# Two-layer encoder with window, latent and grouped attention and gated output

A Trainium2 kernel in Tile, and a series of changes to it. Each change is traced through the code, then its result is given.

The kernel runs two layers over a 1024 by 1024 input, each with projections, three kinds of attention heads (a, b and c), Silu gates and an output product added to the residual. Most large fp32 operands are split into an F32R high part and a low part, and TensorE sums three products in PSUM where one would do in full precision. The attention work is a table of schedule slots: `put(s, f, pri)` files a step, and `slot` issues the steps of one slot by priority, so slot numbers and priorities give the order of the code. Tiles come from tags with a fixed buffer count, such as 28 for `U`, 6 for `H` and 4 PSUM banks for `T`. Tile orders each access against the accesses written before it, and ScalarE keeps the written order by `manual_schedule`.

## The inputs

The reference program's inputs, by name, type and shape:

~~~text
x: float32 [1, 1024, 1024]
norm_g: float32 [2, 1024]
w_in: float32 [2, 1024, 2848]
a_q_norm_g: float32 [2, 64]
a_k_norm_g: float32 [2, 64]
b_q_lat_norm_g: float32 [2, 256]
b_kv_lat_norm_g: float32 [2, 128]
w_b_q_up: float32 [2, 256, 576]
w_b_kv_up: float32 [2, 128, 768]
b_q_norm_g: float32 [2, 96]
b_k_norm_g: float32 [2, 96]
c_q_norm_g: float32 [2, 64]
c_k_norm_g: float32 [2, 64]
w_out: float32 [2, 1024, 1024]
~~~

## The kernel

This version passes the check below. Parts that the changes do not touch are left out, as marked.

~~~python
import math
from contextlib import ExitStack
import concourse.bass as bass
import concourse.tile as tile
from concourse import mybir
from concourse._compat import with_exitstack
F32 = mybir.dt.float32
F32R = mybir.dt.float32r
I32 = mybir.dt.int32
AF = mybir.ActivationFunctionType
ALU = mybir.AluOpType
AX = mybir.AxisListType
P = 128
SEQ = 1024
NCH = SEQ // P
DEPTH = 2
EPS = 1e-6
RSQRT_SEED = 0x5F3759DF
BQK = 96
AH, BH, CH = 4, 6, 6
N_U = 28
EARLY = {2: (2, 3), 3: (2, 3), 4: (2, 3), 5: (2, 3, 4), 6: (2, 3, 4), 7: (2, 3, 4)}
def late(m):
    e = EARLY.get(m, ())
    n = e[0] if e else 4
    return tuple(range(n)), tuple(k for k in range(n, 8) if k not in e)
@with_exitstack
def hybrid_encoder(
    ctx: ExitStack,
    tc: tile.TileContext,
    x_t, norm_g, w_lat, w_v, w_a, w_c, w_g, w_q_up, w_kv_up, w_out,
    a_g, lat_g, b_g, c_g,
    ident_in, order_in, cosc_in, sinc_in, cosb_in, sinb_in, bias_in,
    out_t,
):
    nc = tc.nc
    V, G, A, T = nc.vector, nc.gpsimd, nc.scalar, nc.tensor
    cp = ctx.enter_context(tc.tile_pool(name="consts", bufs=1))
    sp = ctx.enter_context(tc.tile_pool(name="work", bufs=1))
    pp = ctx.enter_context(tc.tile_pool(name="psum", bufs=2, space=bass.MemoryType.PSUM))
    dp = ctx.enter_context(tc.tile_pool(name="scratch", bufs=1, space=bass.MemoryType.DRAM))
    ctx.enter_context(tc.manual_schedule(engines={mybir.EngineType.Activation}))
    uid = [0]
    def nm(s):
        uid[0] += 1
        return f"{s}_{uid[0]}"
    def U(dt=F32, shape=(P, SEQ)):
        return sp.tile(list(shape), dt, tag="U", name=nm("u"), bufs=N_U)
    def QB(dt=F32, shape=(P, 1152)):
        return sp.tile(list(shape), dt, tag="QB", name=nm("qb"), bufs=8)
    def H(dt=F32, shape=(P, 512)):
        return sp.tile(list(shape), dt, tag="H", name=nm("h"), bufs=6)
    def WR(dt=F32, shape=(P, 512)):
        return sp.tile(list(shape), dt, tag="Wr", name=nm("wr"), bufs=3)
    def WH(shape=(P, 512)):
        return sp.tile(list(shape), F32R, tag="Wh", name=nm("wh"), bufs=4)
    def WL(shape=(P, 512)):
        return sp.tile(list(shape), F32R, tag="Wl", name=nm("wl"), bufs=4)
    def SM(n, tag="sm", bufs=1, dt=F32):
        return sp.tile([P, n], dt, tag=tag, name=nm(tag), bufs=bufs)
    def PS():
        return pp.tile([P, 1024], F32, tag="S", name=nm("S"), bufs=2)
    def PT():
        return pp.tile([P, 512], F32, tag="T", name=nm("T"), bufs=4)
    def PA():
        return pp.tile([P, 512], F32, tag="T", name=nm("acc"), bufs=4)
    def f32(ap):
        return ap.bitcast(F32)
    ident = cp.tile([P, P], F32, name="ident")
    ones = cp.tile([P, P], F32, name="ones")
    V.memset(ones, 1.0)
    pick3 = cp.tile([P, 3], F32, name="pick3")
    V.memset(pick3, 0.0)
    for i, (a, b) in enumerate(((0, 64), (64, 96), (96, 128))):
        V.memset(pick3[a:b, i:i + 1], 1.0)
    cosc = cp.tile([P, NCH, 64], F32, name="cosc")
    sinc = cp.tile([P, NCH, 64], F32, name="sinc")
    cosb = cp.tile([P, NCH, 32], F32, name="cosb")
    sinb = cp.tile([P, NCH, 32], F32, name="sinb")
    def load_tables():
        nc.sync.dma_start(ident, ident_in)
        nc.sync.dma_start(cosb, cosb_in)
        nc.sync.dma_start(sinb, sinb_in)
        nc.sync.dma_start(cosc, cosc_in)
        nc.sync.dma_start(sinc, sinc_in)
# ... lines 86 to 96 left out
    def head_factors(ss, reps, n, r, r2, tag):
        m = NCH * reps
        t = SM(m, tag + "t", 1)
        if r is None:
            V.tensor_scalar(t, ss, 1.0 / n, EPS, ALU.mult, ALU.add)
            return rsqrt(t, m, tag)
        tv = t.rearrange("p (c h) -> p c h", h=reps)
        V.tensor_tensor(tv, ss.rearrange("p (c h) -> p c h", h=reps),
                        r2.unsqueeze(2).to_broadcast([P, NCH, reps]), ALU.mult)
        V.tensor_scalar(t, t, 1.0 / n, EPS, ALU.mult, ALU.add)
        y = rsqrt(t, m, tag)
        yv = y.rearrange("p (c h) -> p c h", h=reps)
        V.tensor_tensor(yv, yv, r.unsqueeze(2).to_broadcast([P, NCH, reps]), ALU.mult)
        return y
    flip = [0]
    def split(raw, hi, lo, eng=None):
        A.activation(hi, raw, AF.Copy)
        if eng is None:
            flip[0] ^= 1
            eng = V if flip[0] else G
        eng.tensor_tensor(lo, raw, f32(hi), ALU.subtract)
    class Stream:
        def __init__(self):
            self.todo, self.ready = [], []
        def add(self, src, shape, wide=False, eng=None):
            self.todo.append((src, shape, wide, eng))
        def fetch(self, depth):
            while self.todo and self.todo[0] and len(self.ready) < depth:
                src, shape, wide, eng = self.todo.pop(0)
                n = math.prod(shape[1:])
                raw = WR()[:, :n]
                if wide:
                    both = QB(F32R)
                    hi, lo = both[:, :n], both[:, n:2 * n]
                else:
                    hi, lo = WH()[:, :n], WL()[:, :n]
                view = raw
                if len(shape) == 3:
                    view = raw.rearrange("p (k c) -> p k c", c=shape[2])
                nc.sync.dma_start(view, src)
                split(raw, hi, lo, eng)
                self.ready.append((hi, lo))
        def hold(self):
            self.todo.append(None)
        def go_on(self):
            assert self.todo.pop(0) is None
        def next(self, depth=3):
            self.fetch(1)
            piece = self.ready.pop(0)
            self.fetch(depth)
            return piece
    ws = Stream()
    def x_prepare(k, x32, g_sb, xh, xl, parts=(slice(0, SEQ),)):
        hi, lo = U(F32R), U(F32R)
        for s in parts:
            A.activation(hi[:, s], x32[:, s], AF.Copy, scale=g_sb[:, k:k + 1])
            V.scalar_tensor_tensor(lo[:, s], x32[:, s], g_sb[:, k:k + 1], f32(hi[:, s]), ALU.mult, ALU.subtract)
        xh.append(hi)
        xl.append(lo)
    def x_square(k, x32, ss):
        if k == 0:
            A.activation(ss, x32, AF.Square)
        else:
            sq = QB()[:, :SEQ]
            A.activation(sq, x32, AF.Square)
            G.tensor_tensor(ss, ss, sq, ALU.add)
    def banks8():
        t0, t1, a0, a1 = PT(), PT(), PA(), PA()
        s0, s1 = PS(), PS()
        return [t0, t1, a0, a1, s0[:, :512], s0[:, 512:], s1[:, :512], s1[:, 512:]]
    def project(n, xh, xl, before=None, depth=3):
        bk = banks8()
        for k in range(8):
            if before is not None:
                before(k)
            wh, wl = ws.next(depth)
            for c in range(NCH):
                o = bk[c][:, :n]
                s = slice(c * P, (c + 1) * P)
                T.matmul(o, xh[k][:, s], wh, start=(k == 0), stop=False)
                T.matmul(o, xl[k][:, s], wh, start=False, stop=False)
                T.matmul(o, xh[k][:, s], wl, start=False, stop=(k == 7))
        return bk
    x_scr = dp.tile([SEQ, SEQ], F32, name="x_scr")
    def load_gains(l):
        g = {}
        g["x"] = sp.tile([P, 8], F32, tag="gx", name=nm("gx"), bufs=2)
        nc.sync.dma_start(g["x"], norm_g[l])
        return g
    def load_gains2(l, g):
        g["lat"] = sp.tile([P, 3], F32, tag="glat", name=nm("glat"), bufs=1)
        nc.sync.dma_start(g["lat"], lat_g[l])
        ga = g["a2"] = sp.tile([P, 2], F32, tag="ga", name=nm("ga"), bufs=1)
        for half in range(2):
            nc.sync.dma_start(ga[64 * half:64 * half + 64, :], a_g[l].rearrange("t d -> d t"))
        gb = g["b2"] = sp.tile([P, 2], F32, tag="gb", name=nm("gb"), bufs=1)
        V.memset(gb, 1.0)
        nc.sync.dma_start(gb[0:64, :], b_g[l, :, 0:64].rearrange("t d -> d t"))
        gpe = sp.tile([P, 2, 32], F32, tag="gpe", name=nm("gpe"), bufs=1)
# ... lines 196 to 199 left out
    def make_gains2(g):
        ga, gb, gc2 = g["a2"], g["b2"], g["c2"]
        gaq = sp.tile([P, 1], F32, tag="gaq", name=nm("gaq"), bufs=1)
        V.tensor_scalar(gaq, ga[:, 0:1], 0.125, None, ALU.mult)
        g["aq"], g["ak"] = gaq, ga[:, 1:2]
        gbq = sp.tile([P, 1], F32, tag="gbq", name=nm("gbq"), bufs=1)
        V.tensor_scalar(gbq, gb[:, 0:1], BQK ** -0.5, None, ALU.mult)
        g["bq"], g["bk"] = gbq, gb[:, 1:2]
        gc = sp.tile([P, 8, 64], F32, tag="gc", name=nm("gc"), bufs=1)
# ... lines 209 to 212 left out
    WARM, SK = 12, 3
    MV = 2
    LS, UL = (2, 3, 4), (3, 4, 5)
    stores = []
    def later(f):
        stores.append(f)
    def flush(keep=2):
        while len(stores) > keep:
            stores.pop(0)()
    def layer(l, xh, xl, ss, g, bg_x):
        qk_a = dp.tile([2, 4, P, SEQ], F32, name=nm("qk_a"))
        qc_a = dp.tile([2, 2, P, SEQ], F32, name=nm("qc_a"))
        qk_c = dp.tile([2, 4, P, SEQ], F32, name=nm("qk_c"))
        va = dp.tile([SEQ, AH, P], F32, name=nm("va"))
        vw = dp.tile([SEQ, AH, P], F32, name=nm("vw"))
        vc = dp.tile([SEQ, 2, P], F32, name=nm("vc"))
        vb = dp.tile([SEQ, BH, P], F32, name=nm("vb"))
        x_part = dp.tile([SEQ, SEQ], F32, name=nm("x_part"))
        gates = dp.tile([8, P, SEQ], F32, name=nm("gates"))
# ... lines 232 to 234 left out
        for k in range(8):
            if bg_x is not None:
                bg_x(k)
            wh, wl = ws.next(3)
            if k == 4:
                load_gains2(l, g)
            if k == 5 and l == 0:
                load_tables()
            if k == 7:
                make_gains2(g)
            order = [(m, half) for m in range(3) for half in range(2)]
            if k == 0 and l == 0:
                order.sort(key=lambda e: e[1])
            for m, half in order:
                w = slice(m * P, m * P + P)
                o = bk[m][half]
                s = slice(half * 512, half * 512 + 512)
                T.matmul(o, wh[:, w], xh[k][:, s], start=(k == 0), stop=False)
                T.matmul(o, wh[:, w], xl[k][:, s], start=False, stop=False)
                T.matmul(o, wl[:, w], xh[k][:, s], start=False, stop=(k == 7))
        latr = [U() for _ in range(3)]
        for m in range(3):
# ... lines 257 to 265 left out
        def fold(src, n, out):
            A.activation(tmp[0:n], src[n:2 * n], AF.Copy)
            V.tensor_tensor(out, src[0:n], tmp[0:n], ALU.add)
        def lat_fold():
            fold(lsq[0], 64, pack[0:64])
            for src, out in ((lsq[2], pack[64:96]), (ss, pack[96:128])):
                fold(src, 64, src[0:64])
                fold(src, 32, out)
        lat_h, lat_l = [], []
        def lat_split(m):
            hi, lo = U(F32R), U(F32R)
            gg = g["lat"][:, m:m + 1]
            A.activation(hi, latr[m], AF.Copy, scale=gg)
            V.scalar_tensor_tensor(lo, latr[m], gg, f32(hi), ALU.mult, ALU.subtract)
            lat_h.append(hi)
            lat_l.append(lo)
# ... lines 282 to 285 left out
        def lat_stats():
            o = bkv[7][:, NV:NV + 24]
            for c in range(NCH):
                T.matmul(o[:, 3 * c:3 * c + 3], pack[:, c * P:(c + 1) * P], pick3, start=False, stop=(c == 7),
                         skip_group_check=True)
            st = SM(24, "lst")
            V.tensor_copy(st.rearrange("p (t c) -> p t c", t=3), o.rearrange("p (c t) -> p t c", t=3))
            lf["st"] = st
# ... lines 294 to 319 left out
        NV = 416
        def v_mm(c, k, w):
            wh, wl = w
            o = bkv[c][:, :NV]
            s = slice(c * P, (c + 1) * P)
            T.matmul(o, xh[k][:, s], wh, start=(k == 0), stop=False)
            T.matmul(o, xl[k][:, s], wh, start=False, stop=False)
            T.matmul(o, xh[k][:, s], wl, start=False, stop=(k == 7))
# ... lines 328 to 340 left out
        kpe = sp.tile([P, NCH, 32], F32, tag="kpe", name=nm("kpe"), bufs=1)
# ... lines 342 to 390 left out
        credit = [0.0]
        def run(us, turns=True):
            credit[0] += us
            i = 0
# ... lines 395 to 404 left out
        def task(cost, f, on_pe=False):
            tasks.append((cost, f, on_pe))
# ... lines 407 to 409 left out
        def b_stat(t, c):
            raw = (qraw, kraw)[t][c // 2][:, c % 2, :]
            sq = U()[:, :576]
            A.activation(sq, raw, AF.Square)
            V.tensor_reduce(ssb4[:, t, c, :], sq.rearrange("p (h d) -> p h d", d=BQK), op=ALU.add, axis=AX.X)
        def b_factor():
            t = SM(2 * NCH * BH, "bt")
            V.tensor_scalar(t, ssb, 1.0 / BQK, EPS, ALU.mult, ALU.add)
            bf["f"] = rsqrt(t, 2 * NCH * BH, "fb").rearrange("p (t c h) -> p t c h", t=2, h=BH)
        def b_norm(t, j):
            raw = (qraw, kraw)[t][j]
            v = raw.rearrange("p c (h d) -> p (c h) d", d=BQK)
            f = bf["f"][:, t, 2 * j:2 * j + 2, :].rearrange("p c h -> p (c h)")
            (G if t else V).tensor_tensor(v, v, f.unsqueeze(2).to_broadcast([P, 2 * BH, BQK]), ALU.mult)
# ... lines 424 to 450 left out
        def evac_raw(bk):
            tiles = []
            for c in range(NCH):
                if c % 2 == 0:
                    tiles.append(U(F32, (P, 2, 512)))
                A.activation(tiles[-1][:, c % 2, :], bk[c], AF.Copy)
            return tiles
# ... lines 458 to 490 left out
        def hd_stat(raw, dst, j):
            sq = U()
            A.activation(sq, raw[j].rearrange("p c n -> p (c n)"), AF.Square)
            V.tensor_reduce(dst[:, 16 * j:16 * j + 16], sq.rearrange("p (h d) -> p h d", d=64), op=ALU.add, axis=AX.X)
# ... lines 495 to 497 left out
        def c_factor():
            cf["f"] = head_factors(ssc, 8, 64, r, r2, "fa")
        def c_norm(j):
            v = craw[j].rearrange("p c (h d) -> p (c h) d", d=64)
            V.tensor_tensor(v, v, cf["f"][:, 16 * j:16 * j + 16].unsqueeze(2).to_broadcast([P, 16, 64]), ALU.mult)
            G.tensor_tensor(craw[j], craw[j],
                            g["c"].rearrange("p h d -> p (h d)").unsqueeze(1).to_broadcast([P, 2, 512]), ALU.mult)
# ... lines 505 to 529 left out
        def a_factor():
            af["f"] = head_factors(ssa, 8, 64, r, r2, "fa")
        def a_norm(j):
            v = araw[j].rearrange("p c (h d) -> p (c h) d", d=64)
            V.tensor_tensor(v, v, af["f"][:, 16 * j:16 * j + 16].unsqueeze(2).to_broadcast([P, 16, 64]), ALU.mult)
# ... lines 535 to 543 left out
        def spread_r():
            ps = PS()
            for c in range(NCH):
                d = H()[:, :P]
                V.tensor_scalar(d, ident, r[:, c:c + 1], None, ALU.mult)
                T.matmul(ps[:, c * P:(c + 1) * P], ones, d, start=True, stop=True)
            A.activation(r_bc, ps, AF.Copy)
# ... lines 551 to 581 left out
        QT, KT, VT, TAB = {}, {}, {}, {}
# ... lines 583 to 598 left out
        LO, HI = slice(0, 64), slice(64, 128)
# ... lines 600 to 609 left out
        def k_load(src, hd, first):
            n = hd[1]
            rows = slice(64 * (n % 2), 64 * (n % 2) + 64)
            KT[hd] = [(QB(F32R)[:, :SEQ] if hd[0] == "a" else U(F32R)) for _ in range(2)]
            for i in range(2):
                for half in (LO, HI):
                    nc.sync.dma_start(f32(KT[hd][i][half, :]), src[i, first + n // 2, rows, :])
        def v_load(src, hd):
            kind, h = hd
            t = (QB if kind == "c" else U)(F32R)[:, :SEQ].rearrange("p (c e) -> p c e", e=P)
            VT[hd] = t
            nc.sync.dma_start(f32(t), src[:, h, :].rearrange("(c p) e -> p c e", p=P))
        def v_block(hd, j):
            kind, h = hd
            return VT[hd if kind == "b" else ("c", h // 3)][:, j, :]
# ... lines 625 to 642 left out
        def soft(hd, c):
            ps, nmax = Sx.pop((hd, c))
            p = U()
            den = SM(1, "den", 6)
            A.activation(p, ps, AF.Exp, bias=nmax, accum_out=den)
            Pt[hd, c] = (p, den)
        def norm(hd, c):
            p, den = Pt[hd, c]
            rec = SM(1, "rec", 6)
            V.reciprocal(rec, den)
            G.tensor_scalar(p, p, rec, 1.0, ALU.mult, ALU.mult)
        accs, PTs = {}, {}
        def split_pt(ps):
            ph, pl = WH(), WL()
            A.activation(ph, ps, AF.Copy)
            V.tensor_tensor(pl, ps, f32(ph), ALU.subtract)
            return ph, pl
# ... lines 660 to 667 left out
        def tv_v(hd, half, j):
# ... lines 669 to 673 left out
            T.matmul(acc, w, ph, start=(j == 0), stop=False)
            T.matmul(acc, w, pl, start=False, stop=(j == 7))
        def feat(hd):
            kind, h = hd
            n = h + {"a": 0, "b": AH, "c": AH + BH}[kind]
            return n // 2, n % 2
        def gate_load(fc):
            gt = U()
            nc.sync.dma_start(gt, gates[fc])
            pairs[fc] = [U(), gt]
        def fin_gate(fc, half):
            y, gt = pairs[fc]
            w = slice(half * 512, half * 512 + 512)
            if fc < AH // 2:
                yv = y.rearrange("p (r i) -> p i r", r=4)[:, P * half:P * half + P, :]
                gv = gt[:, w].rearrange("p (i r) -> p i r", r=4)
                G.tensor_tensor(gv, yv, gv, ALU.mult)
                return
            (V if fc == 7 else G).tensor_tensor(y[:, w], y[:, w], gt[:, w], ALU.mult)
        def fin_split(fc, half):
            y, gt = pairs[fc]
            if fc < AH // 2:
                y = gt
            w = slice(half * 512, half * 512 + 512)
            if half == 0:
                yh[fc], yl[fc] = U(F32R), U(F32R)
            else:
                pairs.pop(fc)
            if fc in HI_POOL:
                G.tensor_scalar(yh[fc][:, w], y[:, w], 1.0, 1.0, ALU.mult, ALU.mult)
            else:
                A.activation(yh[fc][:, w], y[:, w], AF.Copy)
            (V if fc == 7 else G).tensor_tensor(yl[fc][:, w], y[:, w], f32(yh[fc][:, w]), ALU.subtract)
        def tv_end(hd, half):
            acc = accs.pop((hd, half))
            fc, par = feat(hd)
            if fc not in pairs:
                gate_load(fc)
            rows = slice(64 * par, 64 * par + 64)
            y = pairs[fc][0]
            out = y[rows, half * 512:half * 512 + 512]
            t1 = H()
            A.activation(t1[rows], acc[HI], AF.Copy)
            if hd in ADD_DVE:
                V.tensor_tensor(out, acc[LO], t1[rows], ALU.add)
                return
            t0 = H()
            A.activation(t0[rows], acc[LO], AF.Copy)
            G.tensor_tensor(out, t0[rows], t1[rows], ALU.add)
        Vs, Vcl, Sa, Pa, Xa, Xe = {}, {}, {}, {}, {}, {}
        order = sp.tile([P, 264], F32, tag="gc", name=nm("order"), bufs=1)
# ... lines 725 to 736 left out
        def a_load_tab(h):
            tab = sp.tile([P, 768], F32, tag="tab", name=nm("tab"), bufs=2)
            nc.sync.dma_start(tab, bias_in[h])
            TAB[h] = tab
        def a_win(n):
            k0 = 128 * n - 64
            return k0, (64 if n == 0 else 0), (192 if n == 7 else 256)
        def a_s(h, m):
            if m == 0:
                Xa[h] = sp.tile([P, 2, 24], F32, tag="st", name=nm("st"), bufs=3)
# ... lines 747 to 750 left out
            for n in (2 * m, 2 * m + 1):
# ... lines 752 to 754 left out
                ks = [k.rearrange("p (r x i) -> p x r i", r=4, i=16)[:, (k0 + a) // 64:(k0 + b) // 64]
                      for k in (kh, kl)]
                T.matmul(o[:, a:b], qt, ks[0], start=True, stop=False)
                T.matmul(o[:, a:b], qt, ks[1], start=False, stop=True)
                c0 = 256 * m + 128 * (n % 2)
                qs = qc[:, c0:c0 + 128]
                ks = [k[:, 256 * m:256 * m + 256] for k in (kh, kl)]
                T.matmul(o[:, 256:512], qs, ks[0], start=True, stop=False)
                T.matmul(o[:, 256:512], qs, ks[1], start=False, stop=True)
            nmx = Xa[h][:, 0]
            tab = TAB[h]
# ... lines 766 to 782 left out
        def a_x1(h):
            st = Xa[h]
            z = SM(64, "z", 1)
            V.tensor_tensor(z.rearrange("p (t c b) -> p t c b", t=2, b=4),
                            st[:, :, 16:24].unsqueeze(3).to_broadcast([P, 2, 8, 4]),
                            pick[:, 0:1, :].unsqueeze(1).to_broadcast([P, 2, 8, 4]), ALU.mult)
            Xe[h] = z
        def a_x1p(h):
            z = Xe[h]
            ps = Xe[h] = PT()
            T.matmul(ps[:, 0:64], perm[:, 0, :], z, start=True, stop=True)
        def a_x2(h):
            st = Xa[h]
# ... lines 796 to 808 left out
        def a_x3(h):
            A.activation(Xe[h], Xe[h], AF.Exp)
# ... lines 811 to 825 left out
        def a_x4p(h):
            sc, z = Xa[h]
            ps = PT()
            T.matmul(ps[:, 0:32], perm[:, 1, :], z[:, 0:32], start=True, stop=True)
            Xa[h] = [sc, ps]
        def a_x5(h):
# ... lines 832 to 838 left out
        def a_norm_w(h, n):
            pt = Pa[h, n // 2][:, n % 2, :]
            a, b = (64 if n == 0 else 0), (192 if n == 7 else 256)
            G.tensor_scalar(pt[:, a:b], pt[:, a:b], Xa[h][0][:, n:n + 1], 1.0, ALU.mult, ALU.mult)
        def a_norm_c(h, n):
            pt = Pa[h, n // 2][:, n % 2, :]
            G.tensor_scalar(pt[:, 256:512], pt[:, 256:512], Xa[h][1][:, n:n + 1], 1.0, ALU.mult, ALU.mult)
        def a_t(h, i):
            ps = PT()
            def pw(n):
                return Pa[h, n // 2][:, n % 2, :]
            if i < 4:
                for kb in range(2):
                    for s in range(2):
                        o = kb * 256 + s * P
                        T.transpose(ps[:, o:o + P], pw(2 * i + s)[:, 256 + kb * P:256 + (kb + 1) * P], ident)
                PTs["a", h, i] = split_pt(ps)
                return
            blocks = ((1, 2), (3, 4), (5, 6), (7,))[i - 4]
            for x, b in enumerate(blocks):
                T.transpose(ps[:, x * 256:x * 256 + P], pw(b - 1)[:, 128:256], ident)
                T.transpose(ps[:, x * 256 + P:x * 256 + 256], pw(b)[:, 0:128], ident)
            if i < 7:
                PTs["a", h, i] = split_pt(ps)
                return
            T.transpose(ps[0:64, 256:384], pw(0)[:, 64:128], ident)
            T.transpose(ps[0:64, 384:512], pw(7)[:, 128:192], ident)
            ph, pl = WH(), WL()
            parts = ((slice(0, P), slice(0, 256)), (LO, slice(256, 512)))
            for rows, cols in parts:
                A.activation(ph[rows, cols], ps[rows, cols], AF.Copy)
            for rows, cols in parts:
                V.tensor_tensor(pl[rows, cols], ps[rows, cols], f32(ph[rows, cols]), ALU.subtract)
            PTs["a", h, i] = (ph, pl)
        def a_v(h, i):
            ph, pl = PTs.pop(("a", h, i))
            if i < 4:
                if i % 2 == 0:
                    accs["a", h, "c"] = PA()
                o = accs["a", h, "c"][LO, (i % 2) * 256:(i % 2) * 256 + 256]
                for kb in range(2):
                    w = Vcl[h][:, 2 * i + kb, :]
                    s = slice(kb * 256, kb * 256 + 256)
                    T.matmul(o, w[:, LO], ph[:, s], start=(kb == 0), stop=False)
                    T.matmul(o, w[:, LO], pl[:, s], start=False, stop=False)
                    T.matmul(o, w[:, HI], ph[:, s], start=False, stop=(kb == 1))
                if i % 2 == 1:
                    a_end(h, "c", i // 2)
                return
            if i == 4:
                accs["a", h, 0] = PA()
            if i == 5:
                accs["a", h, 1] = PA()
            def mm(half, q0, w, rows, cols, start=False, stop=False):
                o = accs["a", h, half][LO, q0 * P:q0 * P + (cols.stop - cols.start)]
                T.matmul(o, w[rows, LO], ph[rows, cols], start=start, stop=False, skip_group_check=True)
                T.matmul(o, w[rows, LO], pl[rows, cols], start=False, stop=False, skip_group_check=True)
                T.matmul(o, w[rows, HI], ph[rows, cols], start=False, stop=stop, skip_group_check=True)
            full = slice(0, P)
            if i == 4:
                mm(0, 0, Vs[h][:, 1, :], full, slice(0, 256), start=True)
                mm(0, 1, Vs[h][:, 2, :], full, slice(256, 512))
            elif i == 5:
                mm(0, 2, Vs[h][:, 3, :], full, slice(0, 256))
                mm(0, 3, Vs[h][:, 4, :], full, slice(256, 384))
                mm(1, 0, Vs[h][:, 4, :], full, slice(384, 512), start=True)
            elif i == 6:
                mm(1, 0, Vs[h][:, 5, :], full, slice(0, 256))
                mm(1, 1, Vs[h][:, 6, :], full, slice(256, 512))
            else:
                mm(0, 0, Vs[h][:, 0, :], LO, slice(256, 384), stop=True)
                mm(1, 2, Vs[h][:, 7, :], full, slice(0, 256))
                mm(1, 3, Vs[h][:, 8, :], LO, slice(384, 512), stop=True)
                a_end(h, 0, 0)
                a_end(h, 1, 1)
                for n in range(4):
                    Pa.pop((h, n))
        a_parts = {}
        def a_end(h, what, half):
            acc = accs.pop(("a", h, what))
            fc, par = feat(("a", h))
            if fc not in pairs:
                gate_load(fc)
            rows = slice(64 * par, 64 * par + 64)
            y = pairs[fc][0]
            if what == "c":
                A.activation(y[rows, half * 512:half * 512 + 512], acc[LO], AF.Copy)
            else:
                yv = y.rearrange("p (r s i) -> p s r i", r=4, s=2)[rows, half]
                V.tensor_tensor(yv, acc[LO].rearrange("p (i r) -> p r i", r=4), yv, ALU.add)
        Fw, Fx, Fp = {}, {}, {}
        def f_load(m):
            ks = EARLY[m]
            n = len(ks) * P
            raw = WR()[:, :n]
            if 2 * n <= 512:
                both = H(F32R)
                hi, lo = both[:, :n], both[:, n:2 * n]
            else:
                hi, lo = H(F32R)[:, :n], H(F32R)[:, :n]
            nc.sync.dma_start(raw.rearrange("p (k c) -> p k c", c=P), w_out[l, m, :, ks[0]:ks[-1] + 1, :])
            G.tensor_scalar(hi, raw, 1.0, 1.0, ALU.mult, ALU.mult)
            G.tensor_tensor(lo, raw, f32(hi), ALU.subtract)
            Fw[m] = (hi, lo)
            t = Fx[m] = U()
            nc.sync.dma_start(t, (x_t if l == 0 else x_scr)[m * P:(m + 1) * P, :])
        def f_mm(m, half):
            ps = Fp[m, half] = PT()
            hi, lo = Fw[m]
            s = slice(half * 512, half * 512 + 512)
            n = len(EARLY[m])
            for i, k in enumerate(EARLY[m]):
                w = slice(i * P, i * P + P)
                T.matmul(ps, hi[:, w], yh[k][:, s], start=(i == 0), stop=False)
                T.matmul(ps, hi[:, w], yl[k][:, s], start=False, stop=False)
                T.matmul(ps, lo[:, w], yh[k][:, s], start=False, stop=(i == n - 1))
        def f_add(m, half):
            t = Fx[m][:, half * 512:half * 512 + 512]
            V.tensor_tensor(t, Fp.pop((m, half)), t, ALU.add)
            if half:
                nc.sync.dma_start(x_part[m * P:(m + 1) * P, :], Fx.pop(m))
        base_a = 16 * BH
        LAG_D = 12
        AS0, AT0, AD, FB, GS, DV, AV = -15, 4, 4, -1, 4, 2, 2
        FA = (10, 14)
        ADD_DVE = [('c', h) for h in range(CH)]
        HI_POOL = ()
        OW, OF, ON, OP = 23, 15, 2, 4.5
        CHAIN = ((2, 6), (4, 4.5), (5, 0), (5, 1.5), (6, 0), (8, 4.5), (9, 0))
        start = {hd: 16 * i + (8 * AH + AT0 if hd[0] == "c" else 0) for i, hd in enumerate(heads)}
        at_slot = {}
        def put(s, f, pri=5):
            at_slot.setdefault(s, []).append((pri, len(at_slot.get(s, [])), f))
        for i, hd in enumerate(heads):
            for c in range(NCH):
                s = start[hd] + 2 * c - LAG_D
                put(s, lambda hd=hd, c=c: qk(hd, c), 4)
                put(s + 2, lambda hd=hd, c=c: soft(hd, c), 2)
                put(s + 3, lambda hd=hd, c=c: norm(hd, c), 0)
        last_dense = base_a - 2 - LAG_D
        def a_slot(k):
            return base_a + AS0 + AD * k // 2
        for h in range(AH):
            for m in range(4):
# ... lines 983 to 987 left out
            for (d, pri), f in zip(CHAIN, (a_x1, a_x1p, a_x2, a_x3, a_x4, a_x4p, a_x5)):
                put(s + d, lambda h=h, f=f: f(h), pri)
            t0 = base_a + AT0 + 8 * h
            for n in range(8):
                put(t0 - 2 + n // 2, lambda h=h, n=n: a_norm_c(h, n), 6)
            for i, ns in enumerate(((0, 1, 2), (3, 4), (5, 6), (7,))):
                for n in ns:
                    put(t0 + 2 + i, lambda h=h, n=n: a_norm_w(h, n), 6)
        for i, hd in enumerate(heads):
            for half in range(2):
                for j in range(8):
                    s = start[hd] + 8 * half + j
                    put(s, lambda hd=hd, half=half, j=j: tv_t(hd, half, j), 1)
                    put(s + DV, lambda hd=hd, half=half, j=j: tv_v(hd, half, j), 9)
                s = start[hd] + 8 * half + 8 + DV
                put(s, lambda hd=hd, half=half: tv_end(hd, half), 1)
                fc, par = feat(hd)
                if par:
                    d = FB if hd == ("b", BH - 1) else 0
                    put(s + 2 + d, lambda fc=fc, half=half: fin_gate(fc, half), 6)
                    put(s + 4 + d, lambda fc=fc, half=half: fin_split(fc, half), 6)
        for h in range(AH):
            for i in range(8):
                s = base_a + AT0 + 8 * h + i
                put(s, lambda h=h, i=i: a_t(h, i), 1)
                put(s + AV, lambda h=h, i=i: a_v(h, i), 5)
            if h % 2:
                for half in range(2):
                    put(base_a + AT0 + 8 * h + FA[0] + half, lambda h=h, half=half: fin_gate(h // 2, half), 6)
                    put(base_a + AT0 + 8 * h + FA[1] + half, lambda h=h, half=half: fin_split(h // 2, half), 6)
        F0, FN, FP, FL = -10, 5, 6.5, 8
        for i, m in enumerate(EARLY):
            s = base_a + F0 + FN * i
            put(s - FL, lambda m=m: f_load(m), 9)
            for half in range(2):
                put(s + 2 * half, lambda m=m, half=half: f_mm(m, half), FP)
                put(s + 2 * half + 1, lambda m=m, half=half: f_add(m, half), 6)
        turns = (-23, -22, -19, -17)
        for i, hd in enumerate(heads):
            kind, h = hd
            s = start[hd]
            if kind == "b":
                put(s - 18 if h else s - 6, lambda hd=hd: v_load(vb, hd), 8)
                for t in (0, 1):
                    for half in range(2):
                        put(s + turns[2 * t + half], lambda h=h, t=t, half=half: b_prep(h, t, half), 5)
                continue
            put(s - 22, lambda hd=hd: q_load(qk_c, hd, 0), 8)
            if h % 3 == 0:
                put(s - 20, lambda h=h: k_load(qk_c, ("c", h // 3), 3), 8)
                put(s - 18, lambda h=h: v_load(vc, ("c", h // 3)), 8)
        for h in range(AH):
# ... lines 1040 to 1042 left out
            put(s - 6, lambda h=h: a_load_tab(h), 8)
            put(base_a + AT0 + 8 * h - 8, lambda h=h: a_load_v(h), 8)
        def slot(s):
            for _, _, f in sorted(at_slot.pop(s, []), key=lambda e: e[:2]):
                f()
        def slots(upto):
            while state["slot"] < upto:
                slot(state["slot"])
                state["slot"] += 1
        def last_gate():
            for half, u in enumerate(last_u):
                A.activation(u, u, AF.Silu)
                nc.sync.dma_start(gates[7, :, half * 512:half * 512 + 512], u)
        put(GS, last_gate, 7)
        state["slot"] = min(at_slot)
        def hook(m, k):
            slots(8 * (m - 7) + k - 9 + state["lead"])
# ... lines 1060 to 1065 left out
        nss = QB()[:, :SEQ] if l + 1 < DEPTH else None
        ng = load_gains(l + 1) if l + 1 < DEPTH else None
        def out_part(m, ps, w2, ks, halves=(0, 1)):
            for k in ks:
# ... lines 1070 to 1073 left out
                for half in halves:
                    s = slice(half * 512, half * 512 + 512)
                    o = ps[half] if isinstance(ps, list) else ps[:, s]
                    T.matmul(o, wh[:, w], yh[k][:, s], start=(k == 0), stop=False)
                    T.matmul(o, wh[:, w], yl[k][:, s], start=False, stop=False)
                    T.matmul(o, wl[:, w], yh[k][:, s], start=False, stop=(k == 7))
        def out_half(m, ps, half):
            s = slice(half * 512, half * 512 + 512)
            xr = H()
            nc.sync.dma_start(xr, (x_part if m in EARLY else x_scr)[m * P:(m + 1) * P, s])
            V.tensor_tensor(xr, ps, xr, ALU.add)
            nc.sync.dma_start(out_t[m * P:(m + 1) * P, s], xr)
        def out_end(m, ps):
            xr = QB()[:, :SEQ]
            src = x_part if m in EARLY else x_t if l == 0 else x_scr
            nc.sync.dma_start(xr, src[m * P:(m + 1) * P, :])
            V.tensor_tensor(xr, ps, xr, ALU.add)
            if l + 1 < DEPTH:
                nc.sync.dma_start(x_scr[m * P:(m + 1) * P, :], xr)
                x_prepare(m, xr, ng["x"], nxh, nxl)
                x_square(m, xr, nss)
            else:
                nc.sync.dma_start(out_t[m * P:(m + 1) * P, :], xr)
        end = max(at_slot)
        put(end - OW, ws.go_on, 9)
        for i in range(3):
            put(end - OW + 2 * i, lambda i=i: ws.fetch(i + 1), 9)
        first = {}
        def out_first(m, k):
            if k == 0:
                first[m] = (PS(), [ws.next(), ws.next()])
            out_part(m, *first[m], [k])
        todo = [(m, k) for m in range(2) for k in range(7) if k in sum(late(m), ())]
        for i, (m, k) in enumerate(todo):
            put(min(end, end - OF + i * ON // 2), lambda m=m, k=k: out_first(m, k), OP)
        slots(end + 1)
# ... lines 1110 to 1112 left out
        for m in range(2, 8):
            if m == 7 and l + 1 == DEPTH:
                w2 = [ws.next(), ws.next()]
                both = [PT(), PT()]
                for half in range(2):
# ... lines 1118 to 1120 left out
            ps = PS()
            out_part(m, ps, [ws.next(), ws.next()], sum(late(m), ()))
            out_end(m, ps)
        return nxh, nxl, nss, ng
    for l in range(DEPTH):
        for k in range(8):
            ws.add(w_lat[l, k * P:(k + 1) * P, :], (P, 384))
        for k in range(8):
            ws.add(w_v[l, k * P:(k + 1) * P, :], (P, 416))
        for k in range(8):
            ws.add(w_c[l, k * P:(k + 1) * P, :], (P, 512))
        for k in range(8):
            ws.add(w_a[l, k * P:(k + 1) * P, :], (P, 512))
        for m in range(8):
            for kh in range(2):
                ws.add(w_g[l, m, :, 4 * kh:4 * kh + 4, :], (P, 4, P))
        ws.hold()
        for m in range(8):
            for ks in late(m):
                ws.add(w_out[l, m, :, ks[0]:ks[-1] + 1, :], (P, len(ks), P), True, V if m >= MV else None)
    warm = PT()
    for _ in range(WARM):
        T.matmul(warm[:, :P], ones, ones, start=True, stop=True)
    HALVES = (slice(0, 512), slice(512, SEQ))
    g = {}
    xh, xl = [], []
    ss = QB()[:, :SEQ]
    loaded, done = [], [0]
    def x_load(k):
        while len(loaded) < min(k + 3, 8):
            i = len(loaded)
            t = QB()[:, :SEQ]
            for j, s in enumerate(HALVES if i == 0 else (slice(0, SEQ),)):
                nc.sync.dma_start(t[:, s], x_t[i * P:(i + 1) * P, s])
                if i == 0 and j == 0:
                    g.update(load_gains(0))
                    ws.fetch(1)
            loaded.append(t)
    def bring(k):
        x_load(k)
        while len(xh) < min(k + 2, 8):
            i = len(xh)
            x_prepare(i, loaded[i], g["x"], xh, xl, HALVES if i == 0 else (slice(0, SEQ),))
        while done[0] < (k if k < 7 else 8):
            x_square(done[0], loaded[done[0]], ss)
            done[0] += 1
    for l in range(DEPTH):
        xh, xl, ss, g = layer(l, xh, xl, ss, g, bring if l == 0 else None)
_INS = ["x_t", "norm_g", "w_lat", "w_v", "w_a", "w_c", "w_g", "w_q_up", "w_kv_up", "w_out",
        "a_g", "lat_g", "b_g", "c_g", "ident", "order", "cosc", "sinc", "cosb", "sinb", "bias"]
def _tables():
    import numpy as np
    t = np.arange(SEQ, dtype=np.float32)
    freqs = np.float32(10000.0) ** (np.float32(-2.0) * np.arange(16, dtype=np.float32) / np.float32(32))
    def rot(pos):
        ang = pos[:, None] * freqs[None, :]
        c, s = np.cos(ang), np.sin(ang)
        return np.concatenate([c, c], 1), np.concatenate([-s, s], 1)
    def lay(a):
        return np.ascontiguousarray(a.reshape(NCH, P, -1).transpose(1, 0, 2).astype(np.float32))
    cb, sb = rot(t)
    cr, sr = rot(np.floor(t / 64).astype(np.float32))
    cc, sc = rot(np.mod(t, 64).astype(np.float32))
    cosc = np.concatenate([cr, cc], 1)
    sinc = np.concatenate([sr, sc], 1)
    bias = np.full((AH, P, 768), -1e30, np.float32)
    q = np.arange(P)[:, None]
    k = np.arange(256)[None, :]
    kw = 64 * (k // 64) + 4 * (k % 16) + k % 64 // 16
    for h in range(AH):
        slope = 2.0 ** (-8.0 * (h + 1) / AH)
        d = np.abs(kw - 64 - q)
        bias[h, :, 0:256] = np.where(d <= 64, -slope * d, -1e30)
        for s in range(2):
            d = np.abs(k - (s * P + q))
            c = (d <= 64).astype(np.int64) + (d % 4 == 0)
            bias[h, :, 256 + 256 * s:512 + 256 * s] = np.where(
                c > 0, -slope * 4 * d + np.log(np.maximum(c, 1)), -1e30)
    p = np.arange(P)
    perm = (p[:, None] % 32 == p[None, :] // 4).astype(np.float32)
    pick = np.concatenate([p[:, None] // 32 == np.arange(4), p[:, None] % 4 == np.arange(4)], 1).astype(np.float32)
    return dict(ident=np.eye(P, dtype=np.float32), order=np.concatenate([perm, perm.T, pick], 1), cosc=lay(cosc), sinc=lay(sinc),
                cosb=lay(cb), sinb=lay(sb), bias=bias)
def _layout(x, norm_g, w_in, a_q_norm_g, a_k_norm_g, b_q_lat_norm_g, b_kv_lat_norm_g,
            w_b_q_up, w_b_kv_up, b_q_norm_g, b_k_norm_g, c_q_norm_g, c_k_norm_g, w_out):
    import numpy as np
    L = DEPTH
    w_in = np.asarray(w_in)
    w_out = np.asarray(w_out)
    kv = np.asarray(w_b_kv_up).reshape(L, P, BH, 2, 64).transpose(0, 1, 3, 2, 4).reshape(L, P, 768)
    gcols = np.concatenate([w_in[:, :, 768:1024], w_in[:, :, 1440:1824], w_in[:, :, 2464:2848]], 2)
    def blocks(w):
        return w.reshape(L, 8, P, 8, P).transpose(0, 3, 2, 1, 4)
    lat = np.concatenate([np.asarray(b_q_lat_norm_g), np.asarray(b_kv_lat_norm_g)], 1)
    d = dict(
        x_t=np.asarray(x)[0].T,
        norm_g=np.asarray(norm_g).reshape(L, 8, P).transpose(0, 2, 1),
        w_lat=w_in[:, :, 1024:1408],
# ... lines 1219 to 1229 left out
    )
    d.update(_tables())
    return {n: np.ascontiguousarray(d[n]) for n in _INS}
def kernel(**inputs):
# ... lines 1234 to 1238 left out
    for name, a in _layout(**inputs).items():
        arrays[f"in_{name}_dram"] = a
        args.append(nc.dram_tensor(f"in_{name}_dram", a.shape, mybir.dt.from_np(a.dtype), kind="ExternalInput").ap())
    args.append(nc.dram_tensor("out_0_dram", (SEQ, SEQ), F32, kind="ExternalOutput").ap())
# ... lines 1243 to 1247 left out
~~~

## The check

Each version is built for the chip and then run in the instruction-level simulator with its race detector on. The run must end, and the outputs must be finite and agree with the reference within bounds. A version can fail by a data race (a PSUM bank conflict among them), a semaphore race, a deadlock, NaN or inf, wrong values, a read of memory that it has not written, or a refusal by the build. The simulator fills memory that was never written with NaN and refuses most reads of bytes that still belong to an earlier tile. Tile gives a tile its slot at its first write; tiles of one tag take their slots in the order in which the code first writes them, while other ready work may be reordered; a deadlock over slots is found when the kernel is built.

## Change 1, to the kernel above

~~~diff
--- before.py
+++ after.py
@@ -49,7 +49,7 @@
     def QB(dt=F32, shape=(P, 1152)):
         return sp.tile(list(shape), dt, tag="QB", name=nm("qb"), bufs=8)
     def H(dt=F32, shape=(P, 512)):
-        return sp.tile(list(shape), dt, tag="H", name=nm("h"), bufs=6)
+        return sp.tile(list(shape), dt, tag="H", name=nm("h"), bufs=7)
     def WR(dt=F32, shape=(P, 512)):
         return sp.tile(list(shape), dt, tag="Wr", name=nm("wr"), bufs=3)
     def WH(shape=(P, 512)):
@@ -875,13 +875,12 @@
             if i < 4:
                 if i % 2 == 0:
                     accs["a", h, "c"] = PA()
-                o = accs["a", h, "c"][LO, (i % 2) * 256:(i % 2) * 256 + 256]
+                o = accs["a", h, "c"][:, (i % 2) * 256:(i % 2) * 256 + 256]
                 for kb in range(2):
                     w = Vcl[h][:, 2 * i + kb, :]
                     s = slice(kb * 256, kb * 256 + 256)
-                    T.matmul(o, w[:, LO], ph[:, s], start=(kb == 0), stop=False)
-                    T.matmul(o, w[:, LO], pl[:, s], start=False, stop=False)
-                    T.matmul(o, w[:, HI], ph[:, s], start=False, stop=(kb == 1))
+                    T.matmul(o, w, ph[:, s], start=(kb == 0), stop=False)
+                    T.matmul(o, w, pl[:, s], start=False, stop=(kb == 1))
                 if i % 2 == 1:
                     a_end(h, "c", i // 2)
                 return
@@ -890,10 +889,9 @@
             if i == 5:
                 accs["a", h, 1] = PA()
             def mm(half, q0, w, rows, cols, start=False, stop=False):
-                o = accs["a", h, half][LO, q0 * P:q0 * P + (cols.stop - cols.start)]
-                T.matmul(o, w[rows, LO], ph[rows, cols], start=start, stop=False, skip_group_check=True)
-                T.matmul(o, w[rows, LO], pl[rows, cols], start=False, stop=False, skip_group_check=True)
-                T.matmul(o, w[rows, HI], ph[rows, cols], start=False, stop=stop, skip_group_check=True)
+                o = accs["a", h, half][:, q0 * P:q0 * P + (cols.stop - cols.start)]
+                T.matmul(o, w[rows], ph[rows, cols], start=start, stop=False, skip_group_check=True)
+                T.matmul(o, w[rows], pl[rows, cols], start=False, stop=stop, skip_group_check=True)
             full = slice(0, P)
             if i == 4:
                 mm(0, 0, Vs[h][:, 1, :], full, slice(0, 256), start=True)
@@ -921,11 +919,19 @@
                 gate_load(fc)
             rows = slice(64 * par, 64 * par + 64)
             y = pairs[fc][0]
+            t1 = H()
             if what == "c":
-                A.activation(y[rows, half * 512:half * 512 + 512], acc[LO], AF.Copy)
+                out = y[rows, half * 512:half * 512 + 512]
+                A.activation(t1[rows], acc[HI], AF.Copy)
+                A.activation(out, acc[LO], AF.Copy)
+                G.tensor_tensor(out, out, t1[rows], ALU.add)
             else:
                 yv = y.rearrange("p (r s i) -> p s r i", r=4, s=2)[rows, half]
-                V.tensor_tensor(yv, acc[LO].rearrange("p (i r) -> p r i", r=4), yv, ALU.add)
+                tv = t1[rows].rearrange("p (r i) -> p r i", r=4)
+                lo, hi = (acc[part].rearrange("p (i r) -> p r i", r=4) for part in (LO, HI))
+                A.activation(tv, hi, AF.Copy)
+                V.tensor_tensor(tv, lo, tv, ALU.add)
+                G.tensor_tensor(yv, yv, tv, ALU.add)
         Fw, Fx, Fp = {}, {}, {}
         def f_load(m):
             ks = EARLY[m]
@@ -1015,7 +1021,7 @@
                 for half in range(2):
                     put(base_a + AT0 + 8 * h + FA[0] + half, lambda h=h, half=half: fin_gate(h // 2, half), 6)
                     put(base_a + AT0 + 8 * h + FA[1] + half, lambda h=h, half=half: fin_split(h // 2, half), 6)
-        F0, FN, FP, FL = -10, 5, 6.5, 8
+        F0, FN, FP, FL = -10, 5, 6.5, 5
         for i, m in enumerate(EARLY):
             s = base_a + F0 + FN * i
             put(s - FL, lambda m=m: f_load(m), 9)
@@ -1141,8 +1147,7 @@
     warm = PT()
     for _ in range(WARM):
         T.matmul(warm[:, :P], ones, ones, start=True, stop=True)
-    HALVES = (slice(0, 512), slice(512, SEQ))
-    g = {}
+    g = load_gains(0)
     xh, xl = [], []
     ss = QB()[:, :SEQ]
     loaded, done = [], [0]
@@ -1150,17 +1155,15 @@
         while len(loaded) < min(k + 3, 8):
             i = len(loaded)
             t = QB()[:, :SEQ]
-            for j, s in enumerate(HALVES if i == 0 else (slice(0, SEQ),)):
-                nc.sync.dma_start(t[:, s], x_t[i * P:(i + 1) * P, s])
-                if i == 0 and j == 0:
-                    g.update(load_gains(0))
-                    ws.fetch(1)
+            nc.sync.dma_start(t, x_t[i * P:(i + 1) * P, :])
             loaded.append(t)
     def bring(k):
+        if k == 0:
+            ws.fetch(1)
         x_load(k)
         while len(xh) < min(k + 2, 8):
             i = len(xh)
-            x_prepare(i, loaded[i], g["x"], xh, xl, HALVES if i == 0 else (slice(0, SEQ),))
+            x_prepare(i, loaded[i], g["x"], xh, xl)
         while done[0] < (k if k < 7 else 8):
             x_square(done[0], loaded[done[0]], ss)
             done[0] += 1
@@ -1186,10 +1189,9 @@
     bias = np.full((AH, P, 768), -1e30, np.float32)
     q = np.arange(P)[:, None]
     k = np.arange(256)[None, :]
-    kw = 64 * (k // 64) + 4 * (k % 16) + k % 64 // 16
     for h in range(AH):
         slope = 2.0 ** (-8.0 * (h + 1) / AH)
-        d = np.abs(kw - 64 - q)
+        d = np.abs(k - 64 - q)
         bias[h, :, 0:256] = np.where(d <= 64, -slope * d, -1e30)
         for s in range(2):
             d = np.abs(k - (s * P + q))
~~~

The change folds both column halves of V into one matmul per split part, adding the halves in `a_end`, gives `H` seven buffers, loads early weights later, loads the first input tile whole, and computes `bias` from plain `k`. Two things are to be checked: whether `H` gives each `t1` a slot in first-write order, and whether the window `bias` columns follow the key order of `a_s`.

Each `t1` of `a_end` is written by a ScalarE copy and last read by the `G.tensor_tensor` of the same call. With `FL` 5, `f_load(m)` stands 7 schedule slots before its last reader `f_mm(m, 1)` and row blocks are 5 slots apart, so two blocks hold at most four `H` tiles. At slot 103 a `t1` makes five of seven, and every freeing reader stands earlier in the code.

`a_s` takes `k.rearrange("p (r x i) -> p x r i", r=4, i=16)`, so window column 64x + 16r + i is stored column 256r + 16x + i. Stored neighbours are four tokens apart: the slice `k[:, 256 * m:256 * m + 256]` goes with `-slope * 4 * d`. That column is therefore token 64x + 4i + r.

`d = np.abs(k - 64 - q)` takes the column number as the token. For q = 16, column 4 holds token 16 at distance 64, yet gets 76 and -1e30. Column 16 holds token 1 at distance 79, yet gets 64 and is admitted. The a heads weigh the wrong keys.

Verdict: it gives wrong values.

Result: the version gave wrong values.

~~~text
output 0 (1, 1024, 1024): relative error 6.908e-01 (under 2e-2 is asked for); farthest at (0, 757, 185): -5.058204650878906 for -272.6287841796875
~~~

## Change 2, to the kernel above

~~~diff
--- before.py
+++ after.py
@@ -875,13 +875,12 @@
             if i < 4:
                 if i % 2 == 0:
                     accs["a", h, "c"] = PA()
-                o = accs["a", h, "c"][LO, (i % 2) * 256:(i % 2) * 256 + 256]
+                o = accs["a", h, "c"][:, (i % 2) * 256:(i % 2) * 256 + 256]
                 for kb in range(2):
                     w = Vcl[h][:, 2 * i + kb, :]
                     s = slice(kb * 256, kb * 256 + 256)
-                    T.matmul(o, w[:, LO], ph[:, s], start=(kb == 0), stop=False)
-                    T.matmul(o, w[:, LO], pl[:, s], start=False, stop=False)
-                    T.matmul(o, w[:, HI], ph[:, s], start=False, stop=(kb == 1))
+                    T.matmul(o, w, ph[:, s], start=(kb == 0), stop=False)
+                    T.matmul(o, w, pl[:, s], start=False, stop=(kb == 1))
                 if i % 2 == 1:
                     a_end(h, "c", i // 2)
                 return
@@ -890,10 +889,9 @@
             if i == 5:
                 accs["a", h, 1] = PA()
             def mm(half, q0, w, rows, cols, start=False, stop=False):
-                o = accs["a", h, half][LO, q0 * P:q0 * P + (cols.stop - cols.start)]
-                T.matmul(o, w[rows, LO], ph[rows, cols], start=start, stop=False, skip_group_check=True)
-                T.matmul(o, w[rows, LO], pl[rows, cols], start=False, stop=False, skip_group_check=True)
-                T.matmul(o, w[rows, HI], ph[rows, cols], start=False, stop=stop, skip_group_check=True)
+                o = accs["a", h, half][:, q0 * P:q0 * P + (cols.stop - cols.start)]
+                T.matmul(o, w[rows], ph[rows, cols], start=start, stop=False, skip_group_check=True)
+                T.matmul(o, w[rows], pl[rows, cols], start=False, stop=stop, skip_group_check=True)
             full = slice(0, P)
             if i == 4:
                 mm(0, 0, Vs[h][:, 1, :], full, slice(0, 256), start=True)
@@ -921,11 +919,19 @@
                 gate_load(fc)
             rows = slice(64 * par, 64 * par + 64)
             y = pairs[fc][0]
+            t1 = H()
             if what == "c":
-                A.activation(y[rows, half * 512:half * 512 + 512], acc[LO], AF.Copy)
+                out = y[rows, half * 512:half * 512 + 512]
+                A.activation(t1[rows], acc[HI], AF.Copy)
+                A.activation(out, acc[LO], AF.Copy)
+                G.tensor_tensor(out, out, t1[rows], ALU.add)
             else:
                 yv = y.rearrange("p (r s i) -> p s r i", r=4, s=2)[rows, half]
-                V.tensor_tensor(yv, acc[LO].rearrange("p (i r) -> p r i", r=4), yv, ALU.add)
+                tv = t1[rows].rearrange("p (r i) -> p r i", r=4)
+                lo, hi = (acc[part].rearrange("p (i r) -> p r i", r=4) for part in (LO, HI))
+                A.activation(tv, hi, AF.Copy)
+                V.tensor_tensor(tv, lo, tv, ALU.add)
+                G.tensor_tensor(yv, yv, tv, ALU.add)
         Fw, Fx, Fp = {}, {}, {}
         def f_load(m):
             ks = EARLY[m]
@@ -1015,7 +1021,7 @@
                 for half in range(2):
                     put(base_a + AT0 + 8 * h + FA[0] + half, lambda h=h, half=half: fin_gate(h // 2, half), 6)
                     put(base_a + AT0 + 8 * h + FA[1] + half, lambda h=h, half=half: fin_split(h // 2, half), 6)
-        F0, FN, FP, FL = -10, 5, 6.5, 8
+        F0, FN, FP, FL = -10, 5, 6.5, 5
         for i, m in enumerate(EARLY):
             s = base_a + F0 + FN * i
             put(s - FL, lambda m=m: f_load(m), 9)
~~~

The change runs the matmuls of `a_v` over all 128 columns of V, sums the two partition halves of `acc` in `a_end` through a new `H` tile, and issues `f_load` three slots later. Two things are to be checked: whether the six `H` slots serve `t1` and the `f_load` tiles without a circular wait, and whether both halves of `acc` are fully written before `a_end` reads them.

`f_load` for row blocks 2 to 7 stands at schedule slots 81, 86, 91, 96, 101 and 106, and its last reader `f_mm(m, 1)` at 88, 93, 98, 103, 108 and 113. Blocks 2 to 4 take one `H` tile, the others two. `a_v(h, i)` stands at 102 + 8h + i, so the first `t1` comes at 103 beside four weight tiles: five of six. At 98 `tv_end` takes `t1` and `t0` beside three. Each `t1` is last read inside its own call, so every first write waits only on instructions standing before it.

In `a_v` the weight `w` now has 128 columns, so each matmul writes 128 partitions. For "c", even and odd `i` fill columns 0:256 and 256:512 before `a_end`. For the window, half 0 gets 0:256, 128:384, 256:512, 384:512 and 0:128; half 1 gets 0:128, 0:256, 128:384, 256:512 and 384:512. Both are complete at `i` = 7, where `a_end` follows. Adding `LO` and `HI` brings in just one more term, the product of the two low parts.

Verdict: it passes the check.

Result: the version passed the check.

## Change 3, to the kernel above

~~~diff
--- before.py
+++ after.py
@@ -19,7 +19,7 @@
 BQK = 96
 AH, BH, CH = 4, 6, 6
 N_U = 28
-EARLY = {2: (2, 3), 3: (2, 3), 4: (2, 3), 5: (2, 3, 4), 6: (2, 3, 4), 7: (2, 3, 4)}
+EARLY = {2: (2, 3), 3: (2, 3), 4: (2, 3, 4), 5: (2, 3, 4), 6: (2, 3, 4), 7: (2, 3, 4)}
 def late(m):
     e = EARLY.get(m, ())
     n = e[0] if e else 4
@@ -1017,7 +1017,7 @@
                     put(base_a + AT0 + 8 * h + FA[1] + half, lambda h=h, half=half: fin_split(h // 2, half), 6)
         F0, FN, FP, FL = -10, 5, 6.5, 8
         for i, m in enumerate(EARLY):
-            s = base_a + F0 + FN * i
+            s = base_a + F0 + FN * i + (4 if i > 1 else 0)
             put(s - FL, lambda m=m: f_load(m), 9)
             for half in range(2):
                 put(s + 2 * half, lambda m=m, half=half: f_mm(m, half), FP)
~~~

The change adds feature chunk 4 to the early products of row block 4 and moves the early work of row blocks 4 to 7 four slots later. Two things are to be checked: whether the `H` tiles of successive `f_load` calls get slots without a circular wait, and whether each half of `yh[4]` and `yl[4]` is written by `fin_split` before `f_mm` reads it.

Row blocks 4 to 7 now have s = 100, 105, 110 and 115. `f_load` stands at 92, 97, 102 and 107, and the last reader `f_mm(m, 1)` at 102, 107, 112 and 117. Each takes two `H` tiles, since 2 × 384 exceeds 512. At 102 and 107 `f_mm` has priority 6.5 and `f_load` 9, so the old pair's reader stands first and two blocks hold four tiles. `tv_end` of the last b head at 98 adds `t1` and `t0`, making six of six, and their add stands before the next `f_load`. At 92 only row block 3's single tile is held beside the new pair. No first write waits on a later instruction.

Chunk 4 belongs to b heads 4 and 5. Head 5 starts at 80, and with `FB` = -1 `fin_split(4, 0)` stands at 93 and `fin_split(4, 1)` at 101. `f_mm(4, 0)` reads columns 0:512 at 100 and `f_mm(4, 1)` reads columns 512:1024 at 102. Both writes stand before their reads, so Tile makes each matmul wait. Row blocks 5 to 7 read from 105 on.

Verdict: it passes the check.

Result: the version passed the check.

## Change 4, on top of change 2

~~~diff
--- before.py
+++ after.py
@@ -49,7 +49,7 @@
     def QB(dt=F32, shape=(P, 1152)):
         return sp.tile(list(shape), dt, tag="QB", name=nm("qb"), bufs=8)
     def H(dt=F32, shape=(P, 512)):
-        return sp.tile(list(shape), dt, tag="H", name=nm("h"), bufs=6)
+        return sp.tile(list(shape), dt, tag="H", name=nm("h"), bufs=7)
     def WR(dt=F32, shape=(P, 512)):
         return sp.tile(list(shape), dt, tag="Wr", name=nm("wr"), bufs=3)
     def WH(shape=(P, 512)):
~~~

The change raises the buffer count of the `H` tag from six to seven and leaves all instructions as they are. Two things are to be checked: whether SBUF has room for one more 2 KiB per partition beside the other pools, and whether each `H` tile, in first-write order, gets a slot whose earlier readers can all finish first.

One `H` tile is 512 fp32 values, 2,048 bytes per partition, so seven take 14,336. `U` takes 28 × 4,096 = 114,688, `QB` 8 × 4,608 = 36,864, and `Wr`, `Wh` and `Wl` together 22,528. `tab` takes 6,144, `gc` 2,048, `kpe` 1,024 and the constants 7,180. The sum is 204,812 bytes. The Trainium skill's SBUF page gives about 208 KiB usable, which leaves about 8,000 bytes for the small tiles; the printed ones take at most 384 bytes a buffer.

The `H` tiles of `f_load` are held from 5 slots before `f_mm(m, 0)` to `f_mm(m, 1)`, 7 slots in all. Row blocks come every 5 slots, so two blocks overlap with at most four tiles. A `t1` of `a_end` at slot 103 makes five, and `tv_end` at 98 adds two to three. In `spread_r` each `d` is read by the matmul on the next line. Five of seven is the peak in the `f_load` slots, and every freeing reader stands earlier in the code than the first write it serves.

Verdict: it passes the check.

Result: the version passed the check.

## Change 5, on top of change 4

~~~diff
--- before.py
+++ after.py
@@ -889,9 +889,10 @@
             if i == 5:
                 accs["a", h, 1] = PA()
             def mm(half, q0, w, rows, cols, start=False, stop=False):
-                o = accs["a", h, half][:, q0 * P:q0 * P + (cols.stop - cols.start)]
-                T.matmul(o, w[rows], ph[rows, cols], start=start, stop=False, skip_group_check=True)
-                T.matmul(o, w[rows], pl[rows, cols], start=False, stop=stop, skip_group_check=True)
+                o = accs["a", h, half][LO, q0 * P:q0 * P + (cols.stop - cols.start)]
+                T.matmul(o, w[rows, LO], ph[rows, cols], start=start, stop=False, skip_group_check=True)
+                T.matmul(o, w[rows, LO], pl[rows, cols], start=False, stop=False, skip_group_check=True)
+                T.matmul(o, w[rows, HI], ph[rows, cols], start=False, stop=stop, skip_group_check=True)
             full = slice(0, P)
             if i == 4:
                 mm(0, 0, Vs[h][:, 1, :], full, slice(0, 256), start=True)
~~~

The change makes `mm` in `a_v` write only the `LO` partitions of the window accumulators, with three matmuls per block instead of two, and leaves the matmuls for `i < 4` and `a_end` alone. Two things are to be checked: whether every partition of `acc` that `a_end` reads was written for that tile, and whether each product of V and probability parts enters the sum once.

In the window branch, `a_end` forms `lo, hi` from `acc[part]` for `part in (LO, HI)`, and `A.activation(tv, hi, AF.Copy)` reads partitions 64:128 over all 512 columns. The tile is `accs["a", h, 0]`, taken by `PA()` at `i == 4`, and its only writers are calls of `mm`. Each now has `o = accs["a", h, half][LO, ...]` and a weight of 64 columns, so every matmul writes partitions 0:64. Nothing writes 64:128 of this tile. The bank keeps there what an earlier tile of tag "T" left, and `a_end(h, 0, 0)` at `i` = 7 reads it. The "c" accumulators come earlier and stay whole, because the matmuls for `i < 4` still use all of `w`.

As for the products, `LO` receives `w[rows, LO]` with `ph`, `w[rows, LO]` with `pl` and `w[rows, HI]` with `ph`, each once. That is the complete sum, yet `V.tensor_tensor(tv, lo, tv, ALU.add)` adds the foreign rows to it. A chip would carry those old values into `y` as well.

Verdict: it reads memory that it has not written, or goes out of bounds.

Result: the version read memory that it had not written, or went out of bounds.

~~~text
RuntimeError: Attempt to read data for psum tensor acc_1205_5235 (id: 288) accessed memory that's potentially conflicting with
  - T_1188_5163 (line 64, id: 282)
~~~
